# A change to a kernel

A Trainium2 kernel in raw Bass. Each change is traced through the code before it is run; then its result is given, and at the end why.

## The inputs

From the reference program:

~~~python
D_MODEL = 1024
BATCH = 1
SEQ = 1024
DEPTH = 1
HEAD_DIM = 64
N_HEADS = 8
N_KV_HEADS = 2
GQA_GROUP = N_HEADS // N_KV_HEADS
ATTN_WIDTH = N_HEADS * HEAD_DIM
KV_WIDTH = N_KV_HEADS * HEAD_DIM
POOL_WIDTH = D_MODEL // 2
POOL_WINDOWS = (2, 4, 8, 16)
N_POOL_GROUPS = len(POOL_WINDOWS)
POOL_GROUP_DIM = POOL_WIDTH // N_POOL_GROUPS
MAX_POOL_WINDOW = max(POOL_WINDOWS)
IN_WIDTH = ATTN_WIDTH + 2 * KV_WIDTH + POOL_WIDTH
MIX_WIDTH = ATTN_WIDTH + POOL_WIDTH
WINDOW = 128
BLOCK = 128
ROT_DIM = HEAD_DIM // 4
ROPE_THETA = 500000.0
D_FF = 4 * D_MODEL
N_MOD = 6
EPS = 1e-6
MAX_START = 1024
kernel_name = "hybrid_swa_sink_pool_adaln_block"
_drawn_inputs = setup_inputs
def setup_inputs(seed: int = 0) -> dict:
    key = jax.random.key(seed)
    ks = jax.random.split(key, 20)
    f32 = jnp.float32
    nrm = lambda k, shape, s: jax.random.normal(k, shape, f32) * s
    x = nrm(ks[0], (BATCH, SEQ, D_MODEL), 1.0)
    c = nrm(ks[1], (BATCH, D_MODEL), 1.0)
    start = jax.random.randint(ks[2], (BATCH, 1), 0, MAX_START, dtype=jnp.int32)
    positions = (start + jnp.arange(SEQ, dtype=jnp.int32)[None, :]).astype(jnp.int32)
    return {
        "x": x,
        "c": c,
        "positions": positions,
        "w_ada": nrm(ks[3], (DEPTH, D_MODEL, N_MOD * D_MODEL), 0.5 * D_MODEL ** -0.5),
        "b_ada": nrm(ks[4], (DEPTH, N_MOD * D_MODEL), 0.01),
        "norm1_g": 1.0 + nrm(ks[5], (DEPTH, D_MODEL), 0.05),
        "w_in": nrm(ks[6], (DEPTH, D_MODEL, IN_WIDTH), D_MODEL ** -0.5),
        "q_norm_g": 1.0 + nrm(ks[7], (DEPTH, HEAD_DIM), 0.05),
        "k_norm_g": 1.0 + nrm(ks[8], (DEPTH, HEAD_DIM), 0.05),
        "attn_sinks": nrm(ks[9], (DEPTH, N_HEADS), 0.5),
        "pool_w": nrm(ks[10], (DEPTH, N_POOL_GROUPS, POOL_GROUP_DIM, POOL_GROUP_DIM), POOL_GROUP_DIM ** -0.5),
        "pool_scale": 1.0 + nrm(ks[11], (DEPTH, POOL_WIDTH), 0.1),
        "w_o": nrm(ks[12], (DEPTH, MIX_WIDTH, D_MODEL), MIX_WIDTH ** -0.5),
        "norm2_g": 1.0 + nrm(ks[13], (DEPTH, D_MODEL), 0.05),
        "w_mlp_in": nrm(ks[14], (DEPTH, D_MODEL, D_FF), D_MODEL ** -0.5),
        "w_mlp_out": nrm(ks[15], (DEPTH, D_FF, D_MODEL), D_FF ** -0.5),
    }
def setup_inputs(seed=0):
    import zlib
    import numpy as np
    out = dict(_drawn_inputs(seed))
    spreads = {}
    factors = {'b_ada': 3.505,
     'norm1_g': 5.162,
     'q_norm_g': 8.0,
     'k_norm_g': 8.0,
     'attn_sinks': 200.0,
     'pool_scale': 2.726,
     'norm2_g': 7.256}
    for name, (base, spread) in spreads.items():
        noise = np.random.default_rng([zlib.crc32(name.encode()), seed]).standard_normal(out[name].shape)
        drawn = base * np.exp(spread * noise) if base else spread * noise
        out[name] = __import__('jax').numpy.asarray(drawn.astype(out[name].dtype))
    for name, factor in factors.items():
        out[name] = (out[name] * factor).astype(out[name].dtype)
    return out
~~~

## The kernel

This version passes the check below. Parts that the changes do not touch are left out, as marked.

~~~python
from contextlib import ExitStack
import concourse.bass as bass
import numpy as np
from concourse import mybir
P = 128
F32 = mybir.dt.float32
F32R = mybir.dt.float32r
BF16 = mybir.dt.bfloat16
I32 = mybir.dt.int32
ALU = mybir.AluOpType
ACT = mybir.ActivationFunctionType
AX_X = mybir.AxisListType.X
# ... lines 13 to 33 left out
def build(nc, x, c, positions, w_ada, b_ada, norm1_g, w_in, q_norm_g, k_norm_g, attn_sinks,
# ... lines 35 to 45 left out
    NT = S // P
    KD = D // P
    NBLK = FF // FB
# ... lines 49 to 62 left out
    with ExitStack() as ctx:
# ... lines 64 to 96 left out
        slots = over("slots", [P, NT, D], AT_SLOTS)
        raw = over("raw", [P, RING, 1024], AT_RAW)
        acc = over("acc", [P, D], AT_ACC)
        with ExitStack() as mix_ctx:
            mix_ctx.enter_context(nc.sbuf_tensor("below_mix", [P, AT_R // 4], F32))
            def mb(name, shape, dt=F32):
                return mix_ctx.enter_context(nc.sbuf_tensor(name, shape, dt))
            wih = mb("w_in_hi", [P, KD, IN], F32R)
            wil = mb("w_in_lo", [P, KD, IN], F32R)
            xh = mb("xh", [P, 2, D])
            hTh = mb("hT_hi", [P, KD, P], F32R)
            hTl = mb("hT_lo", [P, KD, P], F32R)
            qkn = mb("qkn", [P, NHD, HEAD_DIM])
            squares = mb("squares", [P, D])
            qT = mb("qT", [P, NH, P], F32R)
            kT = mb("kT", [P, NKV, 2, 2, P], F32R)
            vv = mb("vv", [P, 4, NKV, 2, HEAD_DIM], F32R)
            pr = mb("probs", [P, NKV, G, 2 * P])
            pTh = mb("pT_hi", [P, NKV, 2, G, P], F32R)
            pTl = mb("pT_lo", [P, NKV, 2, G, P], F32R)
            usb = mb("u_rows", [P, 2, PW])
            pooledT = mb("pooledT", [P, PW])
            poolw = mb("pool_w", [P, NP, P])
            band = mb("band", [P, NP, BAND])
            carry = mb("carry", [P, NP, MAX_WINDOW])
            mask = mb("mask", [P, 3 * P])
            gqk = mb("gqk", [P, 2, HEAD_DIM])
            trig = mb("trig", [P, NT, 4, HALF])
            rot = squares[:, AW + KVW:D].rearrange("p (j h a f) -> p j h a f", j=2, a=2, f=HALF)
            junk = pooledT[:, :].bitcast(BF16)
        woh = over("w_o_hi", [P, KD, D], AT_R, F32R)
        wol = over("w_o_lo", [P, KD, D], AT_R + 32 * KB, F32R)
        g1b = acc
        mTh = over("mixT_hi", [P, KD, P], AT_R + 68 * KB, F32R)
        mTl = over("mixT_lo", [P, KD, P], AT_R + 72 * KB, F32R)
        hx = over("hx", [P, D], AT_R + 76 * KB)
        h2F = over("h2T_full", [P, NT, 2, KD, P], AT_H)
        h2T = over("h2T", [P, NT, 2, KD, P], AT_H, F32R)
        junk2 = hx[:, 0:D // 2].bitcast(BF16)
        g2b = over("g2_rows", [P, D], AT_TOP)
        g2in = over("g2_pieces", [P, D], AT_TOP + 4 * KB)
        w1head = over("w1_head", [P, 2, 2, NK, P], AT_TOP, F32R)
        TF = over("t_sums", [P, 3, NK, HS], AT_SLOTS)
        TL = over("t_sums_lo", [P, 3, NK, HS], AT_SLOTS, F32R)
        TH = over("t_sums_hi", [P, 3, NK, HS], AT_R + 36 * KB, F32R)
        w1op = over("w1_operands", [P, 9, 2, NK, P], AT_R, F32R)
        w1sum = over("w1_sums", [P, 3, NK, P], AT_R + 68 * KB)
        actq_a = over("act_quads_a", [P, 4, HS], AT_R + 60 * KB)
        actq_b = over("act_quads_b", [P, 3, HS], AT_R + 74 * KB)
        upt = over("up_temps", [P, 4, HS], AT_SLOTS + 24 * KB)
        OPS2, RAWS2 = 7, 5
        op2_at = (AT_R, AT_R + 8 * KB, AT_R + 36 * KB, AT_R + 44 * KB, AT_R + 16 * KB, AT_R + 24 * KB, AT_R + 52 * KB)
        op2 = [over(f"down_operands{j}", [P, 2, 2, HS], at, F32R) for j, at in enumerate(op2_at)]
        raw2_at = (AT_RAW, AT_RAW + 8 * KB, AT_SLOTS, AT_SLOTS + 8 * KB, AT_SLOTS + 16 * KB)
        raw2 = [over(f"down_raw{j}", [P, 4, HS], at) for j, at in enumerate(raw2_at)]
        chain = over("w2_sums", [P, NBLK, HS], AT_H)
        yR = over("y_first", [P, 4, HS], AT_H + 32 * KB)
        yU = over("y_second", [P, 4, HS], AT_H + 40 * KB)
        xq = over("x2_quads", [P, 2, 4, HS], AT_H + 48 * KB)
        ytmp = over("y_temps", [P, 2, HS], AT_ACC)
        sb("all_places", [P, 204 * KB // 4])
        act_scr = nc.dram_tensor("act_scratch", [7, NBLK, P, HS], F32, kind="Internal").ap()
        x2_scr = nc.dram_tensor("x2_scratch", [NT, P, D], F32, kind="Internal").ap()
        psum = ctx.enter_context(nc.psum_tensor("psum", [P, 8, 512], F32))
        windows = psum[:, 1:3, 0:2 * BAND].rearrange("p b (g s) -> p b g s", s=BAND)
        def bank(j):
            return psum[:, j, :]
        def banks(j):
            return psum[:, j:j + 2, :].rearrange("p b n -> p (b n)")
        stream = [("sh1", k) for k in range(KD)]
        stream += [("sc1", k) for k in range(KD)]
        stream += [("wu", k) for k in range(KD // 2)]
        stream += [("wqkv", k) for k in range(KD)]
        EARLY = len(stream)
        WIDE = RING + NT
        for k in range(KD):
            job, first = ("sh2", 2 * k) if k < 4 else ("sc2", 2 * k - KD)
            stream += [(job, first), (job, first + 1), ("g1", k)]
        stream += [("wo", k) for k in range(KD)]
        stream += [("x", k) for k in range(KD)]
        stream += [("w1", 0), ("w1", 1), ("w1", 2), ("w1", 3)]
        place = {piece: n for n, piece in enumerate(stream)}
        assert EARLY % WIDE == RING and (len(stream) - EARLY) % RING == 0
        EARLY_USE = EARLY // WIDE + 1
# ... lines 181 to 186 stand in the diff
                return n % WIDE, n // WIDE + 1, n - WIDE
            m = n - EARLY
            return m % RING, EARLY_USE + m // RING + 1, n - RING
        def piece_at(n):
            s = buffer_of(n)[0]
            return raw[:, s, :] if s < RING else slots[:, s - RING, :]
        raw_in = [sem(f"raw_in{s}") for s in range(WIDE)]
        c_in, params_in = sem("c_in"), sem("params_in")
        x_in = [sem("x_in0"), sem("x_in1")]
        ident_made = sem("ident_made")
        rows_turned = sem("rows_turned")
        cols_ready = sem("cols_ready")
        exp_c = sem("exp_c")
        angles_ready = sem("angles_ready")
        trig_ready = sem("trig_ready")
        consts_made = sem("consts_made")
        poolw_ready = sem("poolw_ready")
        posf_ready = sem("posf_ready")
        mask_ready = sem("mask_ready")
        mod_summed = sem("mod_summed")
        job_summed = sem("job_summed")
        g1_in, g1_scaled, g1_summed = sem("g1_in"), sem("g1_scaled"), sem("g1_summed")
        mod_turned = sem("mod_turned")
        sc1_turned = sem("sc1_turned")
        mod_taken = sem("mod_taken")
        wu_hi, wu_lo = sem("wu_hi"), sem("wu_lo")
        wqkv_hi, wqkv_lo = sem("wqkv_hi"), sem("wqkv_lo")
        wo_hi = sem("wo_hi")
        wo_lo_pool, wo_lo_dve = sem("wo_lo_pool"), sem("wo_lo_dve")
        x_squared, x_root, x_scaled = sem("x_squared"), sem("x_root"), sem("x_scaled")
        x_turned = sem("x_turned")
        h_made, h_hi, h_lo = sem("h_made"), sem("h_hi"), sem("h_lo")
        u_done, u_kept = sem("u_done"), sem("u_kept")
        band_done, pooled_kept, pout_done, pout_kept = sem("band_done"), sem("pooled_kept"), sem("pout_done"), sem("pout_kept")
        carry_added, carry_kept = sem("carry_added"), sem("carry_kept")
        q_done, kv_done = sem("q_done"), sem("kv_done")
        q_squared, kv_squared, qk_sums, qk_root = sem("q_squared"), sem("kv_squared"), sem("qk_sums"), sem("qk_root")
        q_normed, k_normed, qk_roped = sem("q_normed"), sem("k_normed"), sem("qk_roped")
        qk_turned, qk_hi, qk_lo = sem("qk_turned"), sem("qk_hi"), sem("qk_lo")
        v_hi, v_lo = sem("v_hi"), sem("v_lo")
        scored, max_ready, exped, den_ready, normed = (sem("scored"), sem("max_ready"), sem("exped"),
                                                       sem("den_ready"), sem("normed"))
        p_turned, pT_hi, pT_lo, pv_done, attn_kept = (sem("p_turned"), sem("pT_hi_ready"), sem("pT_lo_ready"),
                                                      sem("pv_done"), sem("attn_kept"))
        attn_shifted = sem("attn_shifted")
        mix_hi, mix_lo = sem("mix_hi"), sem("mix_lo")
        wo_used = sem("wo_used")
        x2_gated = sem("x2_gated")
        x2_ready, x2_squared, x2_root, x2_scaled = sem("x2_ready"), sem("x2_squared"), sem("x2_root"), sem("x2_scaled")
        x2_turned, h2_hi, h2_lo, h2_lo_last = sem("x2_turned"), sem("h2_hi"), sem("h2_lo"), sem("h2_lo_last")
        h2_half = [sem("h2_half0"), sem("h2_half1")]
        g2_in = sem("g2_in")
        act_relu, act_kept = sem("act_relu"), sem("act_kept")
        x2_kept = [sem("x2_kept0"), sem("x2_kept1"), sem("x2_kept2")]
        t_made, t4_made, t3_made, t_hi, t_lo = sem("t_made"), sem("t4_made"), sem("t3_made"), sem("t_hi"), sem("t_lo")
        head_hi, head_lo_pool, head_lo_dve = sem("head_hi"), sem("head_lo_pool"), sem("head_lo_dve")
        head_done, head_relu, head_kept, head_mixed = sem("head_done"), sem("head_relu"), sem("head_kept"), sem("head_mixed")
        w1_summed, w1_hi, w1_lo = sem("w1_summed"), sem("w1_hi"), sem("w1_lo")
        up_done, first_kept, c11_relu, c11_kept, up_mixed = (sem("up_done"), sem("first_kept"), sem("c11_relu"),
                                                             sem("c11_kept"), sem("up_mixed"))
        act_stored = [sem(f"act_stored{q}") for q in range(7)]
        raw2_in = [sem(f"raw2_in{j}") for j in range(RAWS2)]
        w2_summed, op2_hi, op2_lo_pool, op2_lo_dve = sem("w2_summed"), sem("op2_hi"), sem("op2_lo_pool"), sem("op2_lo_dve")
        step_done, tile_done = sem("step_done"), sem("tile_done")
        y_first, y_mixed = sem("y_first_kept"), sem("y_mixed")
        xq_in = [sem("xq_in0"), sem("xq_in1")]
        out_quad = [sem("out_quad0"), sem("out_quad1"), sem("out_quad2")]
        own = {e: sem(f"own_{e}") for e in ("act", "dve", "pool")}
        block = ctx.enter_context(nc.Block())
        def attn_bank(i, kv):
            return bank(7) if kv == 0 and i < NT - 2 else bank(0)
        def p_blocks(i, kv, blk=None):
# ... lines 259 to 274 left out
        DOWN = ("P1", "P6", "P2", "P7", "P5", "P4", "P3")
# ... lines 276 to 283 left out
        Y_COUNT = {what: n + 1 for n, what in enumerate(Y_STEPS)}
# ... lines 285 to 323 left out
        def raw2_landed(eng, n):
            loads = sum(1 + len(W2_LOADS[step_name(m)]) for m in range(n % RAWS2, n + 1, RAWS2))
            eng.wait_ge(raw2_in[n % RAWS2], 16 * loads)
        def w2_summed_by(eng, n):
            if step_name(n) in ("P6", "P5", "P4", "P3"):
                eng.wait_ge(w2_summed, sum(step_name(m) in ("P6", "P5", "P4", "P3") for m in range(n + 1)))
        POOL_STEPS = (0, 2, 4)
        def op2_made(eng, n):
            if n in POOL_STEPS:
                eng.wait_ge(op2_lo_pool, POOL_STEPS.index(n) + 1)
            else:
                eng.wait_ge(op2_lo_dve, n + 1 - sum(m < n for m in POOL_STEPS))
# ... lines 336 to 346 left out
            n = place[piece]
            buf, use, _ = buffer_of(n)
            eng.wait_ge(raw_in[buf], 16 * use)
            return piece_at(n)
        def wo_lo_made(eng, k):
            if k in WO_DVE:
                eng.wait_ge(wo_lo_dve, WO_DVE.index(k) + 1)
            else:
                eng.wait_ge(wo_lo_pool, WO_POOL.index(k) + 1)
        def freed(eng, n):
            before = buffer_of(n)[2]
            if before < 0:
                return
            kind, k = stream[before]
            if kind in ("sh1", "sc1"):
                eng.wait_ge(mod_summed, k + 1 + (KD if kind == "sc1" else 0) + (kind == "sc1" and k == KD - 1))
            elif kind == "g1" and k == 0:
                eng.wait_ge(g1_scaled, 1)
            elif kind == "g1":
                eng.wait_ge(g1_summed, k)
            elif kind in adaln_jobs:
                eng.wait_ge(job_summed, KD * adaln_jobs.index(kind) + k + 1)
            elif kind == "x":
                eng.wait_ge(x2_ready, k + 1)
            elif kind == "wo":
                wo_lo_made(eng, k)
            else:
                eng.wait_ge({"wu": wu_lo, "wqkv": wqkv_lo}[kind], k + 1)
        def source(kind, k):
            if kind == "wu":
                return win[:, 2 * k:2 * k + 2, QKV:IN]
            if kind == "wqkv":
                return win[:, k, 0:QKV]
            if kind == "wo":
                return wo[:, k, :]
            if kind == "x":
                return x_rows[k * P:(k + 1) * P, :]
            if kind == "w1":
                return w1[:, NK * (k % 2):NK * (k % 2) + NK, FB * (k // 2):FB * (k // 2) + FB]
            m = mod_of[kind]
            return wada[:, k, m * D:(m + 1) * D]
        def target(kind, a):
            if kind == "wu":
                return a.rearrange("p (k n) -> p k n", k=2)
            if kind == "wqkv":
                return a[:, 0:QKV]
            if kind == "w1":
                return a.rearrange("p (k n) -> p k n", k=4)
            return a
        rows = pr[:, 0, :, :].rearrange("p h n -> p (h n)")[:, 0:P]
        posi = pr[:, 1, :, :].rearrange("p h n -> p (h n)")[:, 0:P].bitcast(I32)
        scale_row = pr[:, 1, :, :].rearrange("p h n -> p (h n)")[:, 512:1024]
        cin = small[:, 192:200]
        acc_sc = squares[:, :]
        ang = pr[:, 0, :, :].rearrange("p h n -> p (h n)")[:, 2 * P:4 * P]
        ANG = NT * HALF
        @block.sync
        def _(sp):
            def load(n):
                kind, k = stream[n]
                freed(sp, n)
                sp.dma_start(target(kind, piece_at(n)), source(kind, k)).then_inc(raw_in[buffer_of(n)[0]], 16)
            def load_x(t):
                if t >= 2:
                    sp.wait_ge(h_lo, 2 * (t - 1))
                sp.dma_start(xh[:, t % 2, :], x_rows[t * P:(t + 1) * P, :]).then_inc(x_in[t % 2], 16)
            sp.dma_start(cin, c[0].rearrange("(p k) -> p k", k=KD)).then_inc(c_in, 16)
            first_job = place[("sh2", 0)]
            for n in range(first_job):
                load(n)
                if n == 7:
                    load_x(0)
            for t in range(NT):
                if t + 1 < NT:
                    load_x(t + 1)
                if t < 6:
                    for j in range(4):
                        load(first_job + 4 * t + j)
            def keep_x2(i):
                sp.wait_ge(x2_ready, i + 1)
                sp.dma_start(x2_scr[i], slots[:, i, :]).then_inc(x2_kept[x2_part(i)], 16)
            for n in range(place[("wo", 0)], len(stream)):
                kind, k = stream[n]
                if (kind, k) == ("wo", 0):
                    sp.wait_ge(mod_turned, 3)
                    sp.dma_start(g1b[:, :], b_ada[:, G1 * D:G1 * D + D].to_broadcast([P, D])).then_inc(g1_in, 16)
                load(n)
                if kind == "x" and k >= 4:
                    keep_x2(k - 4)
                if kind == "w1":
                    keep_x2(k + 4)
            def load_w1(b):
                if b < 4:
                    head_lo_made(sp, b - 2, "A12")
                    head_lo_made(sp, b - 2, "A22")
                else:
                    sp.wait_ge(w1_lo, 7 * kept_count(b - 2))
                for j in range(2):
                    s = 2 * (b % 2) + j
                    sp.dma_start(target("w1", raw[:, s, :]), source("w1", 2 * b + j)).then_inc(raw_in[s], 16)
            def load_g2(k):
                if k == 0:
                    sp.wait_ge(head_done, head_sum(0, "C22"))
                else:
                    sp.wait_ge(job_summed, 16 + k)
                if k == KD:
                    sp.dma_start(g2in[:, :], b_ada[:, G2 * D:G2 * D + D].to_broadcast([P, D])).then_inc(g2_in, 16)
                else:
                    sp.dma_start(g2in[:, :], source("g2", k)).then_inc(g2_in, 16)
            def store_head(b, quad):
                c_ = {q: c for c, q in HEAD_QUAD.items()}
                if quad in ("A11", "A12", "A22"):
                    sp.wait_ge(head_kept, head_out(b, c_[quad]))
                else:
                    sp.wait_ge(head_mixed, 4 * b + ("S3", "S1", "S2", "S4").index(quad) + 1)
                q = QUADS.index(quad)
                sp.dma_start(act_scr[q, b], act_quad(quad)).then_inc(act_stored[q], 16)
            def store_quad(b, quad):
                if quad == "A11":
                    sp.wait_ge(c11_kept, kept_count(b))
                elif quad in SQUARES:
                    quad_kept(sp, b, quad)
                else:
                    sp.wait_ge(up_mixed, mix_count(b, quad))
                q = QUADS.index(quad)
                sp.dma_start(act_scr[q, b], act_quad(quad)).then_inc(act_stored[q], 16)
            def load_step(n):
                name, f, s = step_name(n), n % NBLK, n % RAWS2
                if n >= RAWS2:
                    op2_made(sp, n - RAWS2)
                else:
                    sp.wait_ge(w1_lo if n < 2 else up_done, (7 * kept_count(NBLK - 2), 7 * kept_count(NBLK - 1), up_count(NBLK - 1, "P5"),
                                                            up_count(NBLK - 1, "P6"), up_count(NBLK - 1, "P4"))[n])
                q = QUADS.index(QUAD_OF[name])
                sp.wait_ge(act_stored[q], 16 * (f + 1))
                sp.dma_start(raw2[s][:, 0, :], act_scr[q, f]).then_inc(raw2_in[s], 16)
                for j, quad in enumerate(W2_LOADS[name]):
                    i, h = int(quad[1]) - 1, int(quad[2]) - 1
                    sp.dma_start(raw2[s][:, 1 + j, :], w2[f, i, :, HS * h:HS * h + HS]).then_inc(raw2_in[s], 16)
            def load_x2(part, first, h):
                for j in range(4):
                    sp.dma_start(xq[:, part, j, :], x2_scr[first + j, :, HS * h:HS * h + HS]).then_inc(xq_in[part], 16)
            def store_out(part, first, h, name):
                for j in range(4):
                    sp.wait_ge(y_mixed, Y_COUNT[name, j])
                    sp.dma_start(out_rows[(first + j) * P:(first + j + 1) * P, HS * h:HS * h + HS],
                                 xq[:, part, j, :]).then_inc(out_quad[part], 16)
            load_w1(2)
            load_w1(3)
            for quad in ("A11", "A12", "A22", "S3", "S1", "S2", "S4"):
                store_head(0, quad)
            load_g2(0)
            for quad in ("A11", "A12", "A22", "S3", "S1", "S2", "S4"):
# ... lines 500 to 550 left out
        def _(act):
# ... lines 552 to 588 left out
            hi_wu(2)
            hi_h(0)
            for k in range(KD):
                a = landed(act, ("wqkv", k))
                nc.scalar.copy(wih[:, k, 0:QKV], a[:, 0:QKV]).then_inc(wqkv_hi, 1)
            def hi_pT(i, kv):
                act.wait_ge(p_turned, 2 * i + kv + 1)
                if i >= 1:
                    act.wait_ge(pv_done, 2 * i + kv - 1)
                for blk in range(1 if i == 0 else 2):
                    nc.scalar.copy(pTh[:, kv, blk, :, :].rearrange("p h q -> p (h q)"), bank(4 + blk)).then_inc(pT_hi, 1)
            def shift_attn(i, kv):
                act.wait_ge(pv_done, 2 * i + kv + 1)
                o = attn_bank(i, kv).rearrange("p (m e q) -> p m e q", e=2, q=P)
                dst = slots[:, i, :].rearrange("p (m q) -> p m q", q=P)
                for e in range(2):
                    ins = nc.scalar.copy(dst[64 * e:64 * e + 64, 2 * kv:2 * kv + 2, :],
                                         o[64 - 64 * e:128 - 64 * e, :, e, :])
                ins.then_inc(attn_shifted, 1)
            def exps(i, kv):
                act.wait_ge(max_ready, 2 * i + kv + 1)
                w = P if i == 0 else 2 * P
                for h in range(G):
                    hh = kv * G + h
                    nc.scalar.activation(pr[:, kv, h, 0:w], pr[:, kv, h, 0:w], ACT.Exp,
                                         bias=negm[:, hh:hh + 1], scale=SCALE, accum_out=den[:, hh:hh + 1])
                nc.scalar.activation(es[:, kv * G:kv * G + G], earg[:, kv * G:kv * G + G], ACT.Exp).then_inc(exped, 1)
            def hi_qk(i):
                act.wait_ge(qk_turned, i + 1)
                if i >= 1:
                    act.wait_ge(scored, 2 * i)
                for e in range(2):
                    r = slice(64 * e, 64 * e + 64)
                    nc.scalar.copy(qT[r, :, :].rearrange("p (m e) q -> p m e q", e=2)[:, :, e, :],
                                   bank(1)[r, :].rearrange("p (m q) -> p m q", q=P))
                nc.scalar.copy(kT[:, :, 0, i % 2, :],
                               psum[:, 2, 0:NKV * P].rearrange("p (g n) -> p g n", g=NKV)).then_inc(qk_hi, 1)
            def keep_pout(i):
                act.wait_ge(pout_done, i + 1)
                nc.scalar.copy(slots[:, i, D - PW:D], bank(7)).then_inc(pout_kept, 1)
            def hi_wo(k):
                a = landed(act, ("wo", k))
                nc.scalar.copy(woh[:, k, :], a).then_inc(wo_hi, 1)
            def hi_mix(i, h):
                if h == 0:
                    act.wait_ge(attn_kept, 2 * i + 2)
                else:
                    act.wait_ge(pout_kept, i + 1)
                if i >= 1:
                    act.wait_ge(wo_used, 2 * (i - 1) + h + 1)
                nc.scalar.copy(mTh[:, 4 * h:4 * h + 4, :],
                               slots[:, i, 512 * h:512 * h + 512].rearrange("p (k n) -> p k n", n=P)).then_inc(mix_hi, 1)
            def scale_g1(k):
                a = landed(act, ("g1", k))
                if k == 0:
                    act.wait_ge(wqkv_lo, KD)
                nc.scalar.activation(slots[:, NT - 1, :] if k == 0 else a, a, ACT.Copy,
                                     scale=silu[:, k:k + 1]).then_inc(g1_scaled, 1)
            for t in range(NT):
                if t >= 2:
                    exps(t - 2, 0)
                act.wait_ge(u_done, t + 1)
                if t >= 2:
                    act.wait_ge(band_done, t - 1)
                nc.scalar.copy(usb[:, t % 2, :], bank(0)).then_inc(u_kept, 1)
                if t >= 1:
                    keep_pout(t - 1)
                if t + 1 < NT:
                    square_x(t + 1)
                if t >= 1:
                    hi_qk(t - 1)
                if t >= 2:
# ... lines 661 to 670 stand in the diff
                nc.scalar.activation(squares[:, 0:AW], bank(6), ACT.Square).then_inc(q_squared, 1)
                if t >= 2:
                    hi_pT(t - 2, 0)
                act.wait_ge(kv_done, t + 1)
                nc.scalar.activation(squares[:, AW:AW + KVW], psum[:, 3, 0:KVW], ACT.Square).then_inc(kv_squared, 1)
                if t >= 4:
                    act.wait_ge(pv_done, 2 * (t - 2))
                nc.scalar.copy(vv[:, t % 4, :, 0, :],
                               psum[:, 3, KVW:2 * KVW].rearrange("p (g d) -> p g d", g=NKV)).then_inc(v_hi, 1)
                if t == NT - 1:
                    hi_mix(0, 0)
                if t >= 2:
                    hi_pT(t - 2, 1)
                    shift_attn(t - 2, 0)
                if t + 1 < NT:
                    hi_h(t + 1)
                else:
                    hi_wo(0)
                act.wait_ge(band_done, t + 1)
                act.wait_ge(x_squared, min(t + 2, NT))
                nc.scalar.copy(pooledT[:, :].rearrange("p (b g s) -> p b g s", b=2, s=P),
                               windows[:, :, :, 0:P]).then_inc(pooled_kept, 1)
                if t == 0:
                    act.wait_ge(angles_ready, 1)
                    nc.scalar.activation(trig[:, :, 1, :], ang[:, 0:ANG].rearrange("p (t f) -> p t f", f=HALF),
                                         ACT.Sin).then_inc(trig_ready, 1)
                    nc.scalar.activation(trig[:, :, 2, :], ang[:, 0:ANG].rearrange("p (t f) -> p t f", f=HALF),
                                         ACT.Sin).then_inc(trig_ready, 1)
                    nc.scalar.activation(trig[:, :, 0, :], ang[:, ANG:2 * ANG].rearrange("p (t f) -> p t f", f=HALF),
                                         ACT.Sin).then_inc(trig_ready, 1)
                    nc.scalar.activation(trig[:, :, 3, :], ang[:, ANG:2 * ANG].rearrange("p (t f) -> p t f", f=HALF),
                                         ACT.Sin).then_inc(trig_ready, 1)
                if t >= 2:
                    shift_attn(t - 2, 1)
            hi_wo(1)
            def square_x2(i):
                act.wait_ge(x2_ready, i + 1)
                if i >= 1:
                    act.wait_ge(x2_turned, 2 * i)
                nc.scalar.activation(junk2, slots[:, i, :], ACT.Square,
                                     accum_out=ss2[:, i:i + 1]).then_inc(x2_squared, 1)
            def scale_x2(i):
                act.wait_ge(x2_root, i + 1)
                nc.scalar.activation(hx[:, :], slots[:, i, :], ACT.Copy, scale=r2[:, i:i + 1]).then_inc(x2_scaled, 1)
            def hi_h2(i, h):
                act.wait_ge(h2_half[h], i + 1)
                nc.scalar.copy(h2T[:, i, 0, 4 * h:4 * h + 4, :], h2F[:, i, 1, 4 * h:4 * h + 4, :]).then_inc(h2_hi, 1)
            def make_h2_half(i):
                act.wait_ge(x2_turned, 2 * i + 2)
                for j in range(4):
                    k = NK + j
                    ins = nc.scalar.activation(h2F[:, i, 1, k, :], x2T_bank(i, 1)[:, j * P:(j + 1) * P], ACT.Identity,
                                               bias=b2[:, k:k + 1], scale=a2[:, k:k + 1])
                ins.then_inc(h2_half[1], 1)
            def hi_head(b, quad):
                if (b, quad) == (0, "A21"):
                    act.wait_ge(wo_used, 2 * NT)
                landed(act, ("w1", 2 * b + int(quad[2]) - 1))
                nc.scalar.copy(head_op(b, quad)[:, 0, :, :], w1_quad(b, quad)).then_inc(head_hi, 1)
            def hi_t(x):
                if x == 2:
                    act.wait_ge(t4_made, 1)
                else:
                    act.wait_ge(t_made, 2 * NK)
                nc.scalar.copy(TH[:, x, :, :], TF[:, x, :, :]).then_inc(t_hi, 1)
            def hi_t3():
                act.wait_ge(t3_made, 1)
                nc.scalar.copy(h2T[:, NK:NT, 0, 0:NK, :], h2F[:, NK:NT, 1, 0:NK, :]).then_inc(t_hi, 1)
            def keep_head(b, c_):
                n, quad = head_out(b, c_), HEAD_QUAD[c_]
                act.wait_ge(head_done, head_sum(b, c_))
                if (b, c_) == (0, "C21"):
# ... lines 743 to 885 left out
            for b in range(HEAD, NBLK):
                last = b + 1 == NBLK
                for n, name in enumerate(UP_NEXT):
# ... lines 889 to 901 left out
                    if not last:
# ... lines 903 to 913 left out
        def _(dve):
# ... lines 915 to 1384 left out
            def gather(n):
                name, first = DOWN[n], 4 * (n % 2)
                for j in range(4):
                    dve.wait_ge(tile_done, 4 * (NBLK * (n + 1) - 1) + j + 1)
                    o, t = bank(first + j), ytmp[:, j % 2, :]
# ... lines 1390 to 1435 left out
        def _(pool):
# ... lines 1437 to 1441 left out
                            pattern=[[-1, P]], channel_multiplier=1).then_inc(ident_made, 1)
            own_p.step(g.memset(mhalf, -0.5))
            pool.wait_ge(ident_made, 2)
            def lo_wu(j):
                a = landed(pool, ("wu", j))
                pool.wait_ge(wu_hi, j + 1)
                g.tensor_tensor(wil[:, 2 * j:2 * j + 2, QKV:IN], a.rearrange("p (k n) -> p k n", k=2),
                                wih[:, 2 * j:2 * j + 2, QKV:IN].bitcast(F32), ALU.subtract).then_inc(wu_lo, 1)
            own_p.step(g.memset(mask[:, 0:2 * P], 0.0))
            own_p.wait()
            own_p.step(g.affine_select(out=mask[:, 0:P], in_=mask[:, 0:P], compare_op=ALU.is_gt, fill=MASKED, base=0,
                                       pattern=[[1, P]], channel_multiplier=-1))
            own_p.step(g.affine_select(out=mask[:, P:2 * P], in_=mask[:, P:2 * P], compare_op=ALU.is_ge, fill=MASKED, base=0,
                                       pattern=[[-1, P]], channel_multiplier=1))
            own_p.wait()
            g.tensor_copy(mask[:, 2 * P:3 * P], mask[:, 0:P]).then_inc(mask_ready, 1)
            def band_of(i, cut, base):
                w, n = POOL_WINDOWS[i], cut.shape[1]
                own_p.step(g.affine_select(out=cut, in_=cut, compare_op=ALU.is_ge, fill=0.0, base=base,
                                           pattern=[[1, n]], channel_multiplier=-1))
                own_p.wait()
                own_p.step(g.affine_select(out=cut, in_=cut, compare_op=ALU.is_ge, fill=0.0, base=w - 1 - base,
                                           pattern=[[-1, n]], channel_multiplier=1))
                own_p.wait()
            def less_token(i, n):
                return g.tensor_tensor(band[:, i, 0:n], band[:, i, 0:n], ident[:, 0:n], ALU.subtract)
            own_p.step(g.memset(band[:, :, P:BAND], 0.0))
            for i, w in enumerate(POOL_WINDOWS):
                own_p.step(g.memset(band[:, i, 0:P], 1.0 / w))
            own_p.wait()
            for i, w in enumerate(POOL_WINDOWS):
                for s in range(w - 1):
                    own_p.step(g.memset(band[:, i, s:s + 1], float(np.float32(1.0) / np.float32(s + 1))))
                own_p.wait()
                band_of(i, band[:, i, 0:P], 0)
                own_p.step(less_token(i, P))
                own_p.wait()
                own_p.step(g.memset(band[:, i, P:BAND], 1.0 / w))
                own_p.wait()
                band_of(i, band[:, i, P:BAND], P)
            own_p.step(g.tensor_copy(small[:, 200:201], small[:, 164:165]))
            pool.wait_ge(own["pool"], own_p.n)
            g.tensor_copy(small[:, 201:202], small[:, 164:165]).then_inc(consts_made, 1)
            def normalise(i, kv):
                pool.wait_ge(den_ready, 2 * i + kv + 1)
                w = P if i == 0 else 2 * P
                r = slice(kv * G, kv * G + G)
                g.tensor_tensor(pr[:, kv, :, 0:w], pr[:, kv, :, 0:w], bcast(rden[:, r], 2, w), ALU.mult).then_inc(normed, 1)
            def root(dst, src, n, done):
                own_p.step(g.tensor_scalar(dst, src, 1.0 / n, EPS, ALU.mult, ALU.add))
                own_p.wait()
                g.tensor_tensor(dst, dst, mhalf[:, 0:dst.shape[1]], ALU.pow).then_inc(done, 1)
            def root_x(t):
                pool.wait_ge(x_squared, t + 1)
                root(rx[:, t:t + 1], ssx[:, t:t + 1], D, x_root)
            root_x(0)
            for j in range(KD // 2):
                lo_wu(j)
            def lo_wo(k):
                pool.wait_ge(wo_hi, k + 1)
                g.tensor_tensor(wol[:, k, :], piece_at(place[("wo", k)]), woh[:, k, :].bitcast(F32),
                                ALU.subtract).then_inc(wo_lo_pool, 1)
            def add_g1(k):
                total = slots[:, NT - 1, :]
                pool.wait_ge(g1_scaled, k + 1)
                if k >= 2:
                    pool.wait_ge(g1_summed, k - 1)
                g.tensor_tensor(total, total, piece_at(place[("g1", k)]), ALU.add).then_inc(g1_summed, 1)
            for t in range(NT):
                if t >= 2:
                    normalise(t - 2, 0)
                if t + 1 < NT:
# ... lines 1514 to 1523 stand in the diff
                root(rq, ssq, HEAD_DIM, qk_root)
                if t == NT - 1:
                    lo_wo(0)
                pool.wait_ge(k_normed, t + 1)
                own_p.step(g.tensor_tensor(qkn[:, 0:NH, :], qkn[:, 0:NH, :], bcast(gqk[:, 0, :], 1, NH), ALU.mult))
                own_p.step(g.tensor_tensor(qkn[:, NH:NHD, :], qkn[:, NH:NHD, :], bcast(gqk[:, 1, :], 1, 2 * NKV), ALU.mult))
                own_p.wait()
                if t == 0:
                    pool.wait_ge(trig_ready, 4)
                part = qkn[:, :, 0:ROT_DIM].rearrange("p h (a f) -> p h a f", a=2)
                for j in range(2):
                    own_p.step(g.tensor_tensor(rot[:, j, :, :, :], part, bcast(trig[:, t, 2 * j:2 * j + 2, :], 1, NHD),
                                               ALU.mult))
                own_p.wait()
                own_p.step(g.tensor_tensor(part[:, :, 0, :], rot[:, 0, :, 0, :], rot[:, 0, :, 1, :], ALU.subtract))
                g.tensor_tensor(part[:, :, 1, :], rot[:, 1, :, 0, :], rot[:, 1, :, 1, :], ALU.add).then_inc(qk_roped, 1)
                if t == 0:
                    pool.wait_ge(band_done, 1)
                    for i, w in enumerate(POOL_WINDOWS):
                        own_p.step(g.memset(band[:, i, 0:w], 1.0 / w))
                        own_p.wait()
                        band_of(i, band[:, i, 0:w], 0)
                        if i + 1 < NP:
                            own_p.step(less_token(i, w))
                            own_p.wait()
                    less_token(NP - 1, POOL_WINDOWS[-1]).then_inc(consts_made, 1)
            def root_x2(i):
                pool.wait_ge(x2_squared, i + 1)
                root(r2[:, i:i + 1], ss2[:, i:i + 1], D, x2_root)
            def lo_h2(i, h):
                pool.wait_ge(h2_hi, 2 * i + h + 1)
                if i >= NK:
                    pool.wait_ge(t_made, 2 * (i - NK) + 2)
                g.tensor_tensor(h2T[:, i, 1, 4 * h:4 * h + 4, :], h2F[:, i, 1, 4 * h:4 * h + 4, :],
                                h2T[:, i, 0, 4 * h:4 * h + 4, :].bitcast(F32), ALU.subtract).then_inc(h2_lo, 1)
            normalise(NT - 2, 0)
            lo_wo(5)
            lo_wo(6)
            normalise(NT - 2, 1)
            root_x2(0)
            normalise(NT - 1, 0)
            lo_h2(0, 0)
            lo_h2(0, 1)
            normalise(NT - 1, 1)
            root_x2(1)
            lo_h2(1, 0)
            root_x2(2)
            lo_h2(1, 1)
            def sum_w1(b):
                for j in range(2):
                    w1_landed(pool, b, j)
                if b == HEAD:
                    pool.wait_ge(wo_used, 2 * NT)
                    pool.wait_ge(x2_turned, 2 * NT)
                else:
                    pool.wait_ge(w1_lo, 7 * kept_count(b - 1))
                q = {name: w1_quad(b, name) for name in ("A11", "A12", "A21", "A22", "S1", "S2", "S3", "S4")}
                g.tensor_tensor(q["S1"], q["A21"], q["A22"], ALU.add).then_inc(w1_summed, 1)
                pool.wait_ge(w1_summed, 4 * (b - HEAD) + 1)
                g.tensor_tensor(q["S2"], q["S1"], q["A11"], ALU.subtract).then_inc(w1_summed, 1)
                g.tensor_tensor(q["S3"], q["A11"], q["A21"], ALU.subtract).then_inc(w1_summed, 1)
                pool.wait_ge(w1_summed, 4 * (b - HEAD) + 3)
                g.tensor_tensor(q["S4"], q["A12"], q["S2"], ALU.subtract).then_inc(w1_summed, 1)
            def lo_w1(b, name):
                pool.wait_ge(w1_hi, up_count(b, name))
                o, quad = w1op[:, w1_slot(b, name), :, :, :], w1_quad(b, QUAD_OF[name])
                g.tensor_tensor(o[:, 1, :, :], quad, o[:, 0, :, :].bitcast(F32), ALU.subtract).then_inc(w1_lo, 1)
            def lo_step(n):
                pool.wait_ge(op2_hi, n + 1)
                o, r = op2[n % OPS2], raw2[n % RAWS2]
                if step_name(n) == "P7":
# ... lines 1595 to 1623 left out
        def _(pe):
# ... lines 1625 to 1627 left out
            def three(o, wh, wl, ah, al, first, last, adds=False):
                mm(o, wh, ah, start=first, stop=False, skip_group_check=adds)
                mm(o, wh, al, start=False, stop=False, skip_group_check=adds)
                return mm(o, wl, ah, start=False, stop=last, skip_group_check=adds)
# ... lines 1632 to 1871 left out
            def up_product(b, name):
# ... lines 1873 to 1881 left out
                elif b < HEAD + 2:
                    pe.wait_ge(head_relu, max(n + 1 for n, out_ in enumerate(HEAD_OUT) if HEAD_BANK[out_] == o))
# ... lines 1884 to 1902 left out
            def head_half(b, c_, quad, tokens, kk, first, last):
                head_lo_made(pe, b, quad)
                w, o = head_op(b, quad), bank(HEAD_BANK[b, c_]).rearrange("p (i s) -> p i s", s=P)
                for k in range(NK):
                    ins = three(o, w[:, 0, k, :], w[:, 1, k, :], h2T[:, tokens, 0, kk + k, :], h2T[:, tokens, 1, kk + k, :],
                                first and k == 0, last and k == NK - 1)
# ... lines 1909 to 1944 left out
            def down_tile(n, j):
                name, p, f = step_name(n), n // NBLK, n % NBLK
                first = 4 * (p % 2)
# ... lines 1948 to 1962 left out
                three(bank(first + j), o[:, 0, 0, cut], o[:, 1, 0, cut], o[:, 0, 1, :], o[:, 1, 1, :],
# ... lines 1964 to 1986 left out
~~~

## The check

Each version is built for the chip and then run in the instruction-level simulator with its race detector on. The run must end, and the outputs must be finite and agree with the reference within bounds. A version can fail by a data race, a semaphore race, a deadlock, NaN or inf, wrong values, a read of memory that it has not written, or a refusal by the build. The simulator fills memory that was never written with NaN and refuses most reads of bytes that still belong to an earlier tile.

## Change 1, to the kernel above

~~~diff
--- before.py
+++ after.py
@@ -181,6 +181,7 @@
         MLP_USE = EARLY_USE + (len(stream) - 4 - EARLY) // RING
         WO_POOL, WO_DVE = (0, 5, 6), (1, 2, 3, 4, 7)
         adaln_jobs = ("sh2", "sc2", "g2")
+        G1_AT = ((), (0,), (1,), (2,), (3,), (4,), (5, 6), (7,))
         mod_of = {"sh1": SH1, "sc1": SC1, "g1": G1, "sh2": SH2, "sc2": SC2, "g2": G2}
         def buffer_of(n):
             if n < EARLY:
@@ -661,10 +662,8 @@
                     exps(t - 2, 1)
                 if t + 1 < NT:
                     scale_x(t + 1)
-                if t < NT - 1:
-                    scale_g1(t)
-                if t == NT - 2:
-                    scale_g1(NT - 1)
+                for k in G1_AT[t]:
+                    scale_g1(k)
                 act.wait_ge(q_done, t + 1)
                 if t >= 1:
                     act.wait_ge(qk_sums, t)
@@ -1514,10 +1513,9 @@
                     root_x(t + 1)
                 if t >= 2:
                     normalise(t - 2, 1)
-                if 1 <= t < NT - 1:
-                    add_g1(t)
-                if t == NT - 2:
-                    add_g1(NT - 1)
+                for k in G1_AT[t]:
+                    if k >= 1:
+                        add_g1(k)
                 pool.wait_ge(qk_sums, t + 1)
                 if t >= 1:
                     pool.wait_ge(k_normed, t)
~~~

### Trace

1. The hunks, in order.
   - Hunk 1 adds the Python tuple `G1_AT = ((), (0,), (1,), (2,), (3,), (4,), (5, 6), (7,))`. It holds eight entries, indexed by the trip `t`.
   - Hunk 2, on the Scalar queue, changes the trip of `scale_g1(k)`. It touches `raw` ring buffers, `slots[:, NT - 1, :]`, `raw_in`, `wqkv_lo` and `g1_scaled`.
   - Hunk 3, on the Pool queue, changes the trip of `add_g1(k)`. It touches the same buffers, plus `g1_scaled` and `g1_summed`.

2. Hunk 1, sizes. SEQ is 1024, so NT = 8. D is 1024, so KD = 8. The tuple has 8 entries covering 0 to 7 once each, in ascending order. The old code placed k = 0 to 6 in trips 0 to 6, with 7 also in trip 6. The new code places 0 in trip 1, 1 in 2, 2 in 3, 3 in 4, 4 in 5, 5 and 6 in trip 6, and 7 in trip 7. Pieces 0 to 4 and 7 therefore come one trip later, while 5 and 6 move from trips 5 and 6 to trip 6.

3. Ring geometry, needed for the refill waits. EARLY = 8 + 8 + 4 + 8 = 28. `assert EARLY % WIDE == RING` with WIDE = RING + 8 requires RING + 8 to divide 36, so RING is 1, 4, 10 or 28. The stream after EARLY has 24 + 8 + 8 + 4 = 44 pieces and must divide by RING, which leaves 1 or 4. `load_w1` uses `raw[:, s, :]` with s up to 3, so RING = 4. With m = n - 28, `buffer_of` returns buffer m % 4 and predecessor m - 4. Piece ("g1", k) sits at m = 3k + 2, so its buffer is refilled by m = 3k + 6.

4. The count of increments. Are the semaphore totals still what the waits expect? `scale_g1` runs 8 times in ascending order and `add_g1` runs for k = 1 to 7 in ascending order. `pool.wait_ge(g1_scaled, k + 1)` and `pool.wait_ge(g1_summed, k - 1)` keep their meaning. The running sum still starts from the k = 0 write into `slots[:, NT - 1, :]`. The arithmetic and its ordering close here.

5. The Sync queue's refills. It runs `for t in range(NT)`: first `load_x(t + 1)`, then for t < 6 `load(first_job + 4 * t + j)`, j = 0 to 3. `first_job` is 28, so its trip t loads m = 4t to 4t + 3. `freed` for a refill over g1 k waits `g1_scaled >= 1` when k = 0, else `g1_summed >= k`. These waits lie in that trip sequence:
   - trip 1: m = 6 waits on g1 0;
   - trip 2: m = 9 waits on g1 1;
   - trip 3: m = 12 waits on g1 2 and m = 15 waits on g1 3;
   - trip 4: m = 18 waits on g1 4;
   - trip 5: m = 21 waits on g1 5.
   Each wait blocks every later DMA that this queue issues, `load_x` of the next tile included.

6. Scalar trip order. Within trip t the printed calls are `square_x(t + 1)`, then `hi_qk(t - 1)`, `exps`, `scale_x(t + 1)`, and only then the g1 loop. Does each g1 piece come before the Scalar queue needs an x tile that the Sync queue cannot yet have issued? Take the trips one by one.

7. Trip 0: `G1_AT[0]` is empty. `square_x(1)` uses tile 1, issued by `load_x(1)` at the start of Sync trip 0. Sync trip 0 loads m = 0 to 3, whose predecessors are the early `wqkv` pieces or their equals in buffer terms, with no g1 wait. Nothing blocks.

8. Trip 1: `square_x(2)` needs `load_x(2)`, issued at the start of Sync trip 1, before the wait of m = 6 on g1 0. `scale_g1(0)` follows in the same Scalar trip and waits for m = 2, loaded in Sync trip 0. The wait for `g1_scaled >= 1` is then met. This trip closes.

9. Trip 2: `square_x(3)` needs `load_x(3)`, the first DMA of Sync trip 2, ahead of m = 9. `scale_g1(1)` needs m = 5, loaded in Sync trip 1 before m = 6. Pool's `add_g1(1)` then gives `g1_summed` = 1 and m = 9 is freed. This trip closes.

10. Trip 3: `square_x(4)` needs `load_x(4)`, first in Sync trip 3. `scale_g1(2)` needs m = 8, loaded in Sync trip 2 as the first of its four. `add_g1(2)` brings `g1_summed` to 2, so m = 12 (j = 0) is issued. Sync then reaches j = 3, which is m = 15, n = 43. Its predecessor is n = 39, m = 11 = 3·3 + 2, that is ("g1", 3). `eng.wait_ge(g1_summed, k)` waits there for 3.

11. Who raises `g1_summed` to 3? Only `add_g1(3)`, which waits `g1_scaled >= 4`, the increment of `scale_g1(3)`. `G1_AT[4] = (3,)` places both in trip 4. On the Scalar queue, `square_x(5)` and `scale_x(5)` come ahead of it in that trip. Tile 5 arrives through `load_x(5)`, the first line of Sync trip 4, which stands behind the blocked m = 15.

12. Could `square_x(5)` proceed without tile 5? Its body is left out. Tile 5 lands in `xh[:, 1, :]` and signals `x_in[1]`; a correct square of it must wait for that load. The Pool side shows the same chain in print: trip 4 runs `root_x(5)`, which waits `x_squared >= 6`, before `add_g1(3)`. So `g1_summed` = 3 needs the sixth square on the Pool path as well. Both routes require the square of tile 5.

13. The cycle is therefore: Sync `load(43)` waits for `add_g1(3)`; `add_g1(3)` waits for `root_x(5)` and for `scale_g1(3)`; these wait for `square_x(5)`; that needs `load_x(5)`; and `load_x(5)` follows `load(43)` on the one Sync queue. No other printed DMA fills tile 5. In the old placement `scale_g1(3)` and `add_g1(3)` ran in trip 3, behind only `square_x(4)` and `root_x(4)`, and tile 4 had been issued before m = 15. The shift by one trip removes that slack.

14. Can the stall be a matter of timing? The Trainium skill's architecture page says each engine has its own instruction stream and meets the others only through semaphores. It also says a DMA's semaphore wait happens on the issuing sequencer before dispatch. The wait thus holds up `load_x(5)` on every schedule.

15. Remaining places. Trips 6 and 7 would give g1 5, 6 and 7. Sync m = 21 waits on g1 5 in its trip 5, before `load_x(7)` of Sync trip 6, while Scalar trip 6 calls `square_x(7)` before `scale_g1(5)`. That is a second cycle of the same shape, one the first prevents from being reached. For m = 18, g1 4 runs in Scalar trip 5 behind `square_x(6)`; `load_x(6)` comes in Sync trip 5, after m = 18, so it is a cycle too. The consumer of the summed `slots[:, NT - 1, :]` is in left-out lines and does not affect the finding.

16. Weighing. No value, space or operand fault shows: the sums, counts and operands are unchanged. The refill wait of m = 15 on g1 3 against `load_x(5)` is certain and comes first. The forecast is that the run stops with Sync, Scalar and Pool waiting on each other in trip 4.

Verdict before the run: it deadlocks (chance of passing: 3 in 100).

### Result

The version deadlocked.

~~~text
DeadlockException: Deadlock detected!
simulate(): machine quiescent with 11 timeline(s) still parked — deadlock:
  Core 0: DVE waits for SP, SP waits for PL, PL waits for DVE.
  Core 0: DVE is stuck at I-3211 (TensorScalarPtr, kernel.py:929): raw_in3 (Sem103) is 96 and must be >= 112. SP I-136 (DMACopy, kernel.py:409) would add 16, but SP is stuck at it; 14 more instructions would add to it.
  Core 0: SP is stuck at I-136 (DMACopy, kernel.py:409): g1_summed (Sem130) is 2 and must be >= 3. PL I-5028 (TensorTensor, kernel.py:1508) would add 1, but comes 5 instructions after I-5019, where PL is stuck; 4 more instructions would add to it.
  Core 0: PL is stuck at I-5019 (TensorTensor, kernel.py:1488): den_ready (Sem173) is 4 and must be >= 5. DVE I-3216 (Reciprocal, kernel.py:1057) would add 1, but comes 3 instructions after I-3211, where DVE is stuck; 11 more instructions would add to it.
  Core 0: PE is stuck at I-6217 (EventSemaphore, just before kernel.py:1625): qk_lo (Sem167) is 3 and must be >= 4. DVE I-3230 (TensorTensor, kernel.py:1065
~~~

## Trying a fix

Steps 10 and 11 found it: I-136 is m = 15, waiting for g1_summed 3. The run closes the loop sooner, through DVE: raw_in3 112 is m = 15's arrival, and den_ready 5 holds normalise(2, 0). Step 15's pieces 4 and 5 need the same advance.

~~~diff
--- before.py
+++ after.py
@@ -182,5 +182,5 @@
         WO_POOL, WO_DVE = (0, 5, 6), (1, 2, 3, 4, 7)
         adaln_jobs = ("sh2", "sc2", "g2")
-        G1_AT = ((), (0,), (1,), (2,), (3,), (4,), (5, 6), (7,))
+        G1_AT = ((), (0,), (1,), (2, 3), (4,), (5,), (6,), (7,))
         mod_of = {"sh1": SH1, "sc1": SC1, "g1": G1, "sh2": SH2, "sc2": SC2, "g2": G2}
         def buffer_of(n):
~~~

Pieces 3, 4 and 5 return to trips 3, 4 and 5, before the squares that wait behind their refills; pieces 0, 1, 2 and 7 stay one trip later. Piece 3 needs only m = 11, which precedes m = 12, so sharing trip 3 with piece 2 is safe. Order and counts stand. The risk is piece 7: a left-out consumer of the complete sum may wait for it before Pool reaches trip 7's add. Chance of passing: 77 in 100.

The patched version passed the check.

The patched version ends and agrees with the reference, so the named wait is cured; it was not run on a chip. The forecast's risk for piece 7 did not come about. The patch gives up the delay of pieces 3, 4 and 5 and keeps that of 0, 1, 2 and 7. No run tested pieces 4 and 5 alone; their need rests partly on the left-out `square_x`.

## Why change 1 failed

The rule comes from the code: one in-order Sync queue stops at a refill, and the release of that refill may not stand behind the consumer of the refilled piece. Before the change `add_g1(3)` ran in Pool trip 3, ahead of `normalise(2, 0)` and so of the wait on DVE. The semaphore wait sits on the issuing sequencer, so a chip would hang too (not run).

The trace in hindsight. The forecast was right, and steps 10 and 11 decided it. The `load_x(5)` route of steps 12 and 13 is a second closure of the same wait, but it rests on the left-out body of `square_x`.

Step 6's list of the Scalar calls is incomplete: `exps(t - 2, 0)`, the `u_done` wait and copy, and `keep_pout(t - 1)` are printed ahead of `square_x(t + 1)`.

Step 13, "behind only `square_x(4)` and `root_x(4)`": false; Pool trip 3 also ran `normalise(1, 0)` and `normalise(1, 1)` first.

Step 14 names the wrong page for its second statement: that a DMA's semaphore wait happens on the issuing sequencer before dispatch stands on the Trainium skill's page "DMA: Bandwidth & Descriptors", not on the architecture page. The statement itself holds.

Step 16, "Sync, Scalar and Pool waiting on each other in trip 4": false; the message names DVE, SP and PL, and SP stands in its trip 3.

Step 15's cycles at m = 18 and m = 21 were not reached; the patched version puts pieces 4 and 5 back in trips 4 and 5, ahead of both.

To carry over. When the release of a ring buffer is moved to a later trip, find the load that refills that buffer, then check both who consumes that load and what the in-order queue issues after it; the moved release may depend on neither, directly or through other queues.
